# A change to a kernel

A Trainium2 kernel in Tile. Each change is traced through the code before it is run; then its result is given, and at the end why.

## The inputs

From the reference program:

~~~python
D_MODEL = 2048
BATCH = 1
SEQ = 256
DEPTH = 1
MIX_WIDTH = D_MODEL
RWKV_WIDTH = MIX_WIDTH // 2
RWKV_HEAD = 64
RWKV_HEADS = RWKV_WIDTH // RWKV_HEAD
DECAY_LORA = 64
AAA_LORA = 64
GATE_LORA = 160
RWKV_LN_EPS = 64e-5
ATT_WIDTH = MIX_WIDTH - RWKV_WIDTH
ATT_HEAD = 128
ATT_HEADS = ATT_WIDTH // ATT_HEAD
ATT_KV_HEADS = 2
IDX_HEADS = 16
IDX_HEAD = 64
TOPK_MAX = 256
Q_BLOCK = 128
ROPE_THETA = 500000.0
N_MEM = 256
CROSS_HEADS = 4
CROSS_HEAD = 128
D_FF = 4 * D_MODEL
NORM_EPS = 1e-5
RWKV_SPLITS = (RWKV_WIDTH, RWKV_WIDTH, RWKV_WIDTH, DECAY_LORA, AAA_LORA, GATE_LORA)
ATT_SPLITS = (ATT_WIDTH, ATT_KV_HEADS * ATT_HEAD, ATT_KV_HEADS * ATT_HEAD,
              IDX_HEADS * IDX_HEAD, IDX_HEAD, IDX_HEADS)
RWKV_COLS = sum(RWKV_SPLITS)
ATT_COLS = sum(ATT_SPLITS)
IN_COLS = RWKV_COLS + ATT_COLS
kernel_name = 'hybrid_rwkv7_dsa_block'
~~~

The reference program's inputs, by name, type and shape:

~~~text
x: float32 [1, 256, 2048]
mem: float32 [1, 256, 2048]
positions: int32 [1, 256]
norm_mix: float32 [1, 2048]
w_in: float32 [1, 2048, 6000]
rwkv_mu: float32 [1, 3360]
w_decay0: float32 [1, 1024]
w_decay_up: float32 [1, 64, 1024]
a0: float32 [1, 1024]
a_up: float32 [1, 64, 1024]
g_up: float32 [1, 160, 1024]
k_k: float32 [1, 1024]
k_a: float32 [1, 1024]
r_k: float32 [1, 16, 64]
lnx_w: float32 [1, 1024]
lnx_b: float32 [1, 1024]
w_mix_out: float32 [1, 2048, 2048]
norm_cross: float32 [1, 2048]
norm_mem: float32 [1, 2048]
w_q_cross: float32 [1, 2048, 512]
w_kv_cross: float32 [1, 2048, 1024]
w_o_cross: float32 [1, 512, 2048]
norm_mlp: float32 [1, 2048]
w_up: float32 [1, 2048, 8192]
w_down: float32 [1, 8192, 2048]
norm_final: float32 [2048]
~~~

## The kernel

This version passes the check below. Parts that the changes do not touch are left out, as marked.

~~~python
import math
from contextlib import ExitStack
import numpy as np
import concourse.bass as bass
import concourse.tile as tile
from concourse import mybir
# ... lines 7 to 12 stand in the diff
AX = mybir.AxisListType
PSUM = bass.MemoryType.PSUM
DRAM = bass.MemoryType.DRAM
P = 128
D = 2048
T = 256
NK = D // P
RW = 1024
HALF = 512
NG = 2
GJ = 4
C = 64
NCH = T // C
AH, AD, AKV = 8, 128, 2
IH, ID = 16, 64
NSEL = 64
CH = 4
# ... lines 30 to 49 left out
def _par_layout():
    off = 0
    for name, n in (("g_mix", NK), ("g_mem", NK), ("g_cross", NK), ("g_mlp", NK), ("mu", 27),
                    ("w0", 8), ("a0", 8), ("kk", 8), ("ka", 8), ("rk", 8), ("lw", 8), ("lb", 8),
                    ("ident", P), ("ones", P), ("gmask", P), ("scan", T), ("causal", P), ("freq", 16)):
        _PAR[name] = (off, n)
# ... lines 56 to 62 stand in the diff
def hybrid_block(ctx: ExitStack, tc: tile.TileContext, I, out, dbg=None):
    nc = tc.nc
    V, S, G, TE = nc.vector, nc.scalar, nc.gpsimd, nc.tensor
    const = ctx.enter_context(tc.tile_pool(name="const", bufs=1))
# ... lines 67 to 73 stand in the diff
            nc.sync.dma_start(dbg[name], ap)
    def s8(shape, name, dt=F32):
# ... lines 76 to 94 stand in the diff
        o, n = _PAR[name]
        if j is None:
            return par[:, o:o + n]
        return par[:, o + j:o + j + 1]
    ident, ones_b, gmask = pc("ident"), pc("ones"), pc("gmask")
    def stream(pack, i, n):
        raw = wpool.tile([P, 1024], F32, tag="raw", bufs=NRAW, name="raw")
        nc.sync.dma_start(raw[:, :n], pack[i][:, :n])
        hi = wpool.tile([P, 1024], F32R, tag="whi", bufs=NHL, name="whi")
# ... lines 104 to 107 left out
    def gemm(pack, ncol, kts, xt, blocks, nk=1, hook=None):
        nbank = 1 + max(b[3] for b in blocks)
        banks = [psg.tile([P, 512], F32, tag="g", name=f"gb{b}") for b in range(nbank)]
        for chunk, k in enumerate(range(0, kts, nk)):
            if hook and k in hook:
                hook[k]()
            n = min(nk, kts - k)
            hi, lo = stream(pack, chunk, n * ncol)
            for kind, col, w, bank, sel in blocks:
                for a in range(n):
# ... lines 118 to 124 stand in the diff
                        TE.matmul(o, wh, xh, start=st_, stop=False, skip_group_check=True)
                        TE.matmul(o, wh, xl, start=False, stop=False, skip_group_check=True)
                        TE.matmul(o, wl, xh, start=False, stop=last, skip_group_check=True)
                    else:
                        o = banks[bank][:, :w]
                        xh, xl = xh[:, sel * P:sel * P + P], xl[:, sel * P:sel * P + P]
# ... lines 131 to 157 stand in the diff
        u = const.tile([P, 2], F32, name=name + "u")
        V.tensor_reduce(v, ssp, axis=AX.X, op=ALU.add)
        V.tensor_scalar(v, v, 1.0 / D, EPS, op0=ALU.mult, op1=ALU.add)
        S.activation(u, v, AF.Sqrt)
        V.reciprocal(y, u)
        V.tensor_tensor(u, y, y, op=ALU.mult)
        V.tensor_tensor(u, u, v, op=ALU.mult)
        V.tensor_scalar(u, u, -0.5, 1.5, op0=ALU.mult, op1=ALU.add)
# ... lines 166 to 193 stand in the diff
    oka = const.tile([P, 8], F32, name="oka")
    lneps = const.tile([P, 1], F32, name="lneps")
    V.tensor_scalar(hw0, pc("w0"), 0.5, None, op0=ALU.mult)
    V.tensor_scalar(ha0, pc("a0"), 0.5, None, op0=ALU.mult)
# ... lines 198 to 201 left out
    nc.scalar.dma_start(lora, I["lora"])
    gup = s4([P, RW], "gup")
    nc.scalar.dma_start(gup, I["gup"][0:P])
    gup2 = s4([32, RW], "gup2")
    nc.scalar.dma_start(gup2, I["gup"][P:160])
    def shift_bank(bank, tiles):
# ... lines 208 to 227 stand in the diff
        for t_ in (sg, sg2):
            S.activation(t_, t_, AF.Tanh, scale=0.5)
            V.tensor_scalar(t_, t_, 0.5, 0.5, op0=ALU.mult, op1=ALU.add)
    def gates():
# ... lines 232 to 248 stand in the diff
                G.memset(vp[g][:, :, 0:C], 0.0)
                G.memset(vp[g][:, :, C + T:], 0.0)
                dst, base = vp[g][:, :, C:C + T], 16
            elif which == "k":
                kx[g] = s4([P, GJ, T], "kx")
                dst, base = kx[g], 8
            else:
                rx[g] = s4([P, GJ, T], "rx")
                dst, base = rx[g], 0
            for b in range(2):
                shift_bank(banks[hf * 2 + b],
                           [(P, base + g * GJ + b * 2 + h, dst[:, b * 2 + h, :]) for h in range(2)])
    st = {}
    c3 = lambda ap: ap.rearrange("p (c t) -> p c t", t=C)
    def rwkv_elem(g):
        AR = s8([P, NCH, GJ, 2, C], "AR")
        BK = s8([P, NCH, GJ, 2, C], "BK")
        bv = s4([P, GJ, T], "bv")
        PC = const.tile([P, NCH, GJ], F32, tag="PC", bufs=2, name="PC")
        st[g] = dict(AR=AR, BK=BK, bv=bv, PC=PC)
        for j in range(GJ):
# ... lines 270 to 307 stand in the diff
            S.activation(bv[:, j, :], bv[:, j, :], AF.Identity, bias=pc("lb", J))
            V.scalar_tensor_tensor(AR[:, :, j, 0, :], c3(k_), nkk[:, J:J + 1], Pp[:, :, 0:C],
                                   op0=ALU.mult, op1=ALU.mult)
            G.tensor_tensor(AR[:, :, j, 1, :], c3(r_), Pp[:, :, 1:], op=ALU.mult)
            G.tensor_tensor(a_, a_, Pi, op=ALU.mult)
            V.scalar_tensor_tensor(a_, k_, pc("kk", J), a_, op0=ALU.mult, op1=ALU.mult)
            for e in range(2):
# ... lines 315 to 328 stand in the diff
                              AR[half[e], c, j].rearrange("p a t -> p (a t)"), start=True, stop=True)
# ... lines 330 to 335 stand in the diff
                r = slice(32 * q, 32 * q + 32)
                G.tensor_copy(nd[r, 2 * i:2 * i + 2], Gm[i][r, :, e, :, 32 * b:32 * b + 32])
        ndd = dram.tile([4, NCH * GJ, 32, 32], F32, name=f"ndd{g}")
        for q in range(4):
            nc.sync.dma_start(ndd[q].rearrange("c s t -> s c t"),
                              nd[32 * q:32 * q + 32].rearrange("s c j t -> s (c j) t"))
        Nb = s4([64, 32, 32], "Nb")
# ... lines 343 to 349 stand in the diff
                                 BK[half[e], c + q // GJ, q % GJ].rearrange("p a t -> p (a t)"),
# ... lines 351 to 360 stand in the diff
            if w > 0:
# ... lines 362 to 367 stand in the diff
        ubd = Ub.rearrange("p s t -> p (s t)")
# ... lines 369 to 379 stand in the diff
        s["U"] = U
        for e in range(2):
            G.memset(U[64 * e + 32:64 * e + 64, :, 0:32], 0.0)
        for q in range(4):
# ... lines 384 to 395 stand in the diff
            for e in range(2):
                r1, r2 = rows[e]
                TE.matmul(p1[r2, q * 32:q * 32 + 32], Gm[c // 2][r1, c % 2, e, j, 32:64], ut[r1, q, :],
                          start=True, stop=True)
        for e in range(2):
            r2 = rows[e][1]
            V.tensor_copy(t1[r2].rearrange("p q t -> p (q t)"), p1[r2])
        for q in range(NCH * GJ):
            for e in range(2):
                r1, r2 = rows[e]
                TE.matmul(p2[r1, q * 32:q * 32 + 32], t1[r2, q, :], U[r2, q, 32:64],
                          start=True, stop=True)
# ... lines 408 to 413 stand in the diff
                G.tensor_copy(Gm[i][h, :, e, :, 0:C], AR[h, 2 * i:2 * i + 2, :, 0, :])
    def rwkv_state(g, yt):
        s = st[g]
        AR, Gms, bkt, X, U, PC, bv = (s[n] for n in ("AR", "Gm", "bkt", "X", "U", "PC", "bv"))
# ... lines 418 to 425 stand in the diff
        je = [(j, e) for j in range(GJ) for e in range(2)]
        for c in range(NCH):
            Gm = Gms[c // 2][:, c % 2]
            for e in range(2):
                if c == 0:
# ... lines 431 to 456 stand in the diff
                    V.tensor_tensor(Sn, src, Sp, op=ALU.add)
# ... lines 458 to 464 stand in the diff
                    TE.matmul(o, Sp[half[e], j, :], AR[half[e], c, j, 1, :], start=True, stop=False)
# ... lines 466 to 481 stand in the diff
            y3 = y.rearrange("p (j t) -> p j t", j=GJ)
            G.tensor_tensor(y3, y3, lwb[:, :, None].to_broadcast([P, GJ, C]), op=ALU.mult)
            ts_ = slice(c * C, c * C + C)
            G.tensor_tensor(y3, y3, bv[:, :, ts_], op=ALU.add)
# ... lines 486 to 491 stand in the diff
    def rope_tables():
        ang = const.tile([P, 2, 16], F32, name="ang")
        pf = const.tile([P, 2], F32, name="pf")
        V.tensor_copy(pf, pos_i)
        V.tensor_tensor(ang, pf[:, :, None].to_broadcast([P, 2, 16]),
                        pc("freq")[:, None, :].to_broadcast([P, 2, 16]), op=ALU.mult)
        magic = 12582912.0
        for w, shift in ((0, 0.25), (1, 0.0)):
            kq = const.tile([P, 2, 16], F32, name=f"kq{w}")
            r = const.tile([P, 2, 16], F32, name=f"rr{w}")
            V.tensor_scalar(kq, ang, 1.0 / TWO_PI, shift, op0=ALU.mult, op1=ALU.add)
            V.tensor_scalar(kq, kq, magic, None, op0=ALU.add)
            V.tensor_scalar(kq, kq, magic, None, op0=ALU.subtract)
            src = ang
            for part in PI_PARTS:
                V.scalar_tensor_tensor(r, kq, -part, src, op0=ALU.mult, op1=ALU.add)
                src = r
            if w == 0:
                V.tensor_scalar(r, r, math.pi / 2, None, op0=ALU.add)
            lim = 3.1415925
            V.tensor_scalar(r, r, lim, -lim, op0=ALU.min, op1=ALU.max)
            S.activation(sc[:, w], r, AF.Sin)
    att = {}
    def att_panel(i):
# ... lines 516 to 536 stand in the diff
            G.tensor_tensor(tv[3], x1, sn, op=ALU.mult)
            V.tensor_tensor(x1, tv[0], tv[1], op=ALU.subtract)
            V.tensor_tensor(x2, tv[2], tv[3], op=ALU.add)
# ... lines 540 to 580 stand in the diff
                    if h == 0:
                        V.tensor_scalar(acc[:, :n], rel[:, :n], w, None, op0=ALU.mult)
# ... lines 583 to 589 stand in the diff
                            fill=-1e30, base=0, channel_multiplier=1)
            for _ in range(NSEL // 8):
# ... lines 592 to 623 stand in the diff
                V.tensor_scalar(mx[:, 0:1], mx[:, 0:1], -scale, None, op0=ALU.mult)
                S.activation(sm[:, :n], sm[:, :n], AF.Exp, bias=mx[:, 0:1], scale=scale,
                             accum_out=mx[:, 1:2])
                V.reciprocal(mx[:, 1:2], mx[:, 1:2])
                V.tensor_scalar(sm[:, :n], sm[:, :n], mx[:, 1:2], None, op0=ALU.mult)
# ... lines 629 to 655 stand in the diff
        cv = s4([P, 2, 512], "cv")
        for b in range(2):
            V.tensor_tensor(ckT[:, 2 * b:2 * b + 2, :], banks[b].rearrange("p (n t) -> p n t", n=2),
                            rsm_bc[:, None, :].to_broadcast([P, 2, T]), op=ALU.mult)
# ... lines 660 to 688 stand in the diff
                q = pan * 2 + b
                dst = hres[q // 2][:, t, q % 2 * 512:q % 2 * 512 + 512]
# ... lines 691 to 708 stand in the diff
                        rsc_bc[:, None, :].to_broadcast([P, 2, T]), op=ALU.mult)
    oh = s4([P, CH, T], "coh", F32R)
# ... lines 711 to 770 stand in the diff
    nc.scalar.dma_start(gfin, bass.AP(tensor=I["gfin"].tensor, offset=I["gfin"].offset, ap=[[0, P], [1, D]]))
# ... lines 772 to 778 stand in the diff
def _chunks(w, nk=1):
    k, n = w.shape
    kt = k // P
    full = kt // nk * nk
    a = w[:full * P].reshape(full // nk, nk, P, n).transpose(0, 2, 1, 3).reshape(full // nk, P, nk * n)
# ... lines 784 to 790 left out
def _host(inputs):
    f = {k: np.asarray(v) for k, v in inputs.items()}
    A = {}
# ... lines 794 to 799 left out
    for i, pr in enumerate(RKV):
# ... lines 801 to 847 left out
def kernel(**inputs):
    import concourse.bacc as bacc
    from concourse.bass_utils import run_bass_kernel_spmd
    A = _host(inputs)
    nc = bacc.Bacc("TRN2", target_bir_lowering=False, num_devices=1)
    I = {k: nc.dram_tensor("in_" + k, a.shape, mybir.dt.from_np(a.dtype), kind="ExternalInput").ap()
# ... lines 854 to 859 left out
~~~

## The check

Each version is built for the chip and then run in the instruction-level simulator with its race detector on. The run must end, and the outputs must be finite and agree with the reference within bounds. A version can fail by a data race, a semaphore race, a deadlock, NaN or inf, wrong values, a read of memory that it has not written, or a refusal by the build. The simulator fills memory that was never written with NaN and refuses most reads of bytes that still belong to an earlier tile. Tile gives a tile its slot at its first write; tiles of one tag take their slots in the order in which the code first writes them, while other ready work may be reordered; a deadlock over slots is found when the kernel is built.

## Change 1, to the kernel above

~~~diff
--- before.py
+++ after.py
@@ -7,6 +7,7 @@
 from concourse._compat import with_exitstack
 F32 = mybir.dt.float32
 F32R = mybir.dt.float32r
+BF16 = mybir.dt.bfloat16
 I32 = mybir.dt.int32
 AF = mybir.ActivationFunctionType
 ALU = mybir.AluOpType
@@ -56,7 +57,7 @@
         off += n
     return off
 NPAR = _par_layout()
-N8, N4, N2, N1 = 12, 8, 6, 12
+N8, N4 = 12, 8
 NRAW, NHL = 4, 3
 RKV = ((("k", 0), ("r", 0)), (("v", 0),), (("k", 1), ("r", 1)), (("v", 1),))
 @with_exitstack
@@ -67,7 +68,7 @@
     wpool = ctx.enter_context(tc.tile_pool(name="wpool", bufs=1))
     sb = ctx.enter_context(tc.tile_pool(name="sb", bufs=1))
     psg = ctx.enter_context(tc.tile_pool(name="psg", bufs=4, space=PSUM))
-    pss = ctx.enter_context(tc.tile_pool(name="pss", bufs=4, space=PSUM))
+    pss = ctx.enter_context(tc.tile_pool(name="pss", bufs=2, space=PSUM))
     dram = ctx.enter_context(tc.tile_pool(name="dram", bufs=1, space=DRAM))
     def dump(name, ap):
         if dbg is not None and name in dbg:
@@ -76,19 +77,46 @@
         return sb.tile(shape, dt, tag="s8", bufs=N8, name=name)
     def s4(shape, name, dt=F32):
         return sb.tile(shape, dt, tag="s4", bufs=N4, name=name)
-    def s2(shape, name, dt=F32):
-        return sb.tile(shape, dt, tag="s2", bufs=N2, name=name)
-    def s1(shape, name, dt=F32):
-        return sb.tile(shape, dt, tag="s1", bufs=N1, name=name)
-    def small_ps(name="sps"):
-        t = pss.tile([P, 512], F32, tag="s", name=name)
-        return t
+    def tr1(shape, name, dt=F32):
+        return sb.tile(shape, dt, tag="r1", bufs=10, name=name)
+    def tr2(shape, name, dt=F32):
+        return sb.tile(shape, dt, tag="r2", bufs=2, name=name)
+    def td1(shape, name, dt=F32):
+        return sb.tile(shape, dt, tag="d1", bufs=6, name=name)
+    def td2(shape, name, dt=F32):
+        return sb.tile(shape, dt, tag="d2", bufs=2, name=name)
+    def psr(name):
+        return pss.tile([P, 512], F32, tag="r", bufs=2, name=name)
+    def psd(name):
+        return pss.tile([P, 512], F32, tag="d", bufs=2, name=name)
+    done, now = {}, [0.0]
+    def mark(key):
+        done[key] = now[0]
+    def run(*gens):
+        live = [[0.0, g, None] for g in gens]
+        while live:
+            ready = [e for e in live if e[2] is None or e[2] in done]
+            assert ready, [e[2] for e in live]
+            for e in ready:
+                if e[2] is not None:
+                    e[0] = max(e[0], done[e[2]])
+                    e[2] = None
+            e = min(ready, key=lambda e: e[0])
+            now[0] = e[0]
+            try:
+                r = next(e[1])
+            except StopIteration:
+                live.remove(e)
+                continue
+            if isinstance(r, str):
+                e[2] = r
+            else:
+                e[0] += r
     def load_half(name, key, q):
         t_ = s8([P, 2, 1024], f"{name}{q}")
         for t in range(2):
             nc.sync.dma_start(t_[:, t, :], I[key][t * P:(t + 1) * P, q * 1024:(q + 1) * 1024])
         return t_
-    x_tm = [load_half("x_tm", "x", q) for q in range(2)]
     par = const.tile([P, NPAR], F32, name="par")
     nc.scalar.dma_start(par, I["par"])
     def pc(name, j=None):
@@ -118,7 +146,7 @@
                     first, last = k + a == 0, k + a == kts - 1
                     c0 = a * ncol + col
                     wh, wl = hi[:, c0:c0 + w], lo[:, c0:c0 + w]
-                    xh, xl = xt[k + a]
+                    xh, xl = operand(xt, k + a)
                     if kind == "B":
                         o = banks[bank][:w, sel * T:sel * T + T]
                         st_ = first and sel == 0
@@ -131,27 +159,38 @@
                         TE.matmul(o, xh, wh, start=first, stop=False)
                         TE.matmul(o, xh, wl, start=False, stop=False)
                         TE.matmul(o, xl, wh, start=False, stop=last)
+            yield sum(b[2] if b[0] == "A" else T for b in blocks) * n * 3 * 0.000422
         return banks
+    def operand(xt, k):
+        if len(xt) > 2:
+            return xt[k]
+        h, l = xt[k // 8]
+        return h[:, k % 8, :], l[:, k % 8, :]
+    def now_(gen):
+        while True:
+            try:
+                next(gen)
+            except StopIteration as e:
+                return e.value
     def b_blocks(ms):
         return [("B", c, m, i // 2, i % 2) for i, (c, m) in enumerate(ms)]
     def a_blocks(n, w):
         return [("A", b * w, w, b * 2 + t, t) for b in range(n) for t in range(2)]
-    def transpose_in(src, gname, xt, k_lo, k_hi):
-        th = s8([P, 8, T], "xth", F32R)
-        tl = s8([P, 8, T], "xtl", F32R)
+    def transpose_in(src, gname, xt, k_lo, k_hi, src_k=0):
+        if k_lo % 8 == 0:
+            xt.append((s8([P, 8, T], "xth", F32R), s8([P, 8, T], "xtl", F32R)))
+        th, tl = xt[-1]
         for k in range(k_lo, k_hi, 2):
-            pt = small_ps("ptr")
+            pt = psd("ptr")
             for a in range(2):
                 for t in range(2):
-                    TE.transpose(pt[:, a * T + t * P:a * T + t * P + P],
-                                 src[(k + a) // 8][:, t, (k + a) % 8 * P:(k + a) % 8 * P + P], ident)
+                    TE.transpose(pt[:, a * T + t * P:a * T + t * P + P], src(t, k + a), ident)
             for a in range(2):
                 g = pc(gname, k + a)
                 pa = pt[:, a * T:a * T + T]
-                h, l = th[:, k + a - k_lo, :], tl[:, k + a - k_lo, :]
+                h, l = th[:, (k + a) % 8, :], tl[:, (k + a) % 8, :]
                 S.activation(h, pa, AF.Copy, scale=g)
                 V.scalar_tensor_tensor(l, pa, g, h.bitcast(F32), op0=ALU.mult, op1=ALU.subtract)
-                xt.append((h, l))
     def rs_from(ssp, name):
         v = const.tile([P, 2], F32, name=name + "v")
         y = const.tile([P, 2], F32, name=name + "y")
@@ -166,28 +205,26 @@
         V.tensor_tensor(y, y, u, op=ALU.mult)
         return y
     def rs_row(rs, name):
-        pt = small_ps("rsr")
+        pt = psd("rsr")
         for t in range(2):
             TE.transpose(pt[:, t * P:t * P + P], rs[:, t:t + 1].to_broadcast([P, P]), ident)
-        r = const.tile([P, T], F32, name=name)
+        r = const.tile([P, T], F32, tag="bc", bufs=2, name=name)
         V.tensor_copy(r, pt[:, :T])
         return r
     def sumsq(ap, acc):
-        scr = s2([P, 512], "scr")
+        scr = td1([P, 512], "scr", BF16)
         S.activation(scr, ap, AF.Square, accum_out=acc)
     def new_ssp(name):
         return const.tile([P, 2, 4], F32, name=name)
-    def sumsq_full(src, name):
-        ssp = new_ssp(name)
-        for t in range(2):
-            for q in range(4):
-                sumsq(src[q // 2][:, t, q % 2 * 512:q % 2 * 512 + 512], ssp[:, t, q:q + 1])
-        return ssp
     xt = []
-    transpose_in(x_tm, "g_mix", xt, 0, 8)
-    transpose_in(x_tm, "g_mix", xt, 8, 16)
-    rs_x = rs_from(sumsq_full(x_tm, "ssx"), "rsx")
-    rsx_bc = rs_row(rs_x, "rsx_bc")
+    ssx = new_ssp("ssx")
+    def x_quarter(q):
+        x_ = s8([P, 2, 512], "x_tm")
+        for t in range(2):
+            nc.sync.dma_start(x_[:, t, :], I["x"][t * P:(t + 1) * P, q * 512:(q + 1) * 512])
+        transpose_in(lambda t, k: x_[:, t, k % 4 * P:k % 4 * P + P], "g_mix", xt, 4 * q, 4 * q + 4)
+        for t in range(2):
+            sumsq(x_[:, t, :], ssx[:, t, q:q + 1])
     hw0 = const.tile([P, 8], F32, name="hw0")
     ha0 = const.tile([P, 8], F32, name="ha0")
     nkk = const.tile([P, 8], F32, name="nkk")
@@ -208,20 +245,25 @@
         n = len(tiles)
         m = max(t[0] for t in tiles)
         pt = sb.tile([P, 2, T + 1], F32, tag="pt", bufs=2, name="pt")
-        df = s2([P, 2, T], "df")
+        df = tr2([P, 2, T], "df")
         G.memset(pt[:m, :n, 0:1], 0.0)
         V.tensor_tensor(pt[:m, :n, 1:], bank[:m, :n * T].rearrange("p (n t) -> p n t", n=n),
-                        rsx_bc[:m, None, :].to_broadcast([m, n, T]), op=ALU.mult)
+                        nx["bc"][:m, None, :].to_broadcast([m, n, T]), op=ALU.mult)
         G.tensor_tensor(df[:m, :n], pt[:m, :n, :T], pt[:m, :n, 1:], op=ALU.subtract)
         for a, (mm, mu, o) in enumerate(tiles):
             V.scalar_tensor_tensor(o, df[:mm, a], pc("mu", mu)[:mm], pt[:mm, a, 1:],
                                    op0=ALU.mult, op1=ALU.add)
     lx = const.tile([P, T], F32, name="lx")
-    sg = s1([P, T], "sg")
-    sg2 = s1([32, T], "sg2")
-    gts = {}
+    sg = tr1([P, T], "sg")
+    sg2 = tr1([32, T], "sg2")
+    gts, nx = {}, {}
     def misc_panel():
-        banks = gemm(I["w_misc"], 288, NK, xt, b_blocks([(0, P), (P, P), (2 * P, 32)]), nk=3)
+        hook = {0: lambda: x_quarter(0)}
+        hook.update({k: (lambda q=q: x_quarter(q)) for q, k in ((1, 3), (2, 6), (3, 12))})
+        banks = yield from gemm(I["w_misc"], 288, NK, xt, b_blocks([(0, P), (P, P), (2 * P, 32)]), nk=3,
+                                hook=hook)
+        nx["rs"] = rs_from(ssx, "rsx")
+        nx["bc"] = rs_row(nx["rs"], "rsx_bc")
         shift_bank(banks[0], [(P, 24, lx), (P, 25, sg)])
         shift_bank(banks[1], [(32, 26, sg2)])
         S.activation(lx[0:64], lx[0:64], AF.Tanh)
@@ -232,17 +274,18 @@
         for g in range(NG):
             gts[g] = s4([P, GJ, T], "gt")
             for jj in range(0, GJ, 2):
-                gp = small_ps("gp")
+                gp = psr("gp")
                 for j in (jj, jj + 1):
                     J = g * GJ + j
                     o = gp[:, (j - jj) * T:(j - jj) * T + T]
                     TE.matmul(o, gup[:, J * P:J * P + P], sg, start=True, stop=False)
                     TE.matmul(o, gup2[:, J * P:J * P + P], sg2, start=False, stop=True)
                 S.activation(gts[g][:, jj:jj + 2, :].rearrange("p j t -> p (j t)"), gp, AF.Copy)
+                yield 1.7
     kx, rx, vp = {}, {}, {}
     def rkv_panel(i):
         n = len(RKV[i])
-        banks = gemm(I[f"w_rkv{i}"], n * 512, NK, xt, b_blocks([(b * P, P) for b in range(4 * n)]), nk=3 - n)
+        banks = yield from gemm(I[f"w_rkv{i}"], n * 512, NK, xt, b_blocks([(b * P, P) for b in range(4 * n)]), nk=3 - n)
         for hf, (which, g) in enumerate(RKV[i]):
             if which == "v":
                 vp[g] = s8([P, GJ, T + 2 * C], "vp")
@@ -270,38 +313,42 @@
             J = g * GJ + j
             k_, r_, v_ = kx[g][:, j, :], rx[g][:, j, :], vp[g][:, j, C:C + T]
             if j % 2 == 0:
-                zb = [small_ps("zw"), small_ps("za")]
+                zb = [psr("zw"), psr("za")]
                 for a in range(2):
                     for i in range(2):
                         h = slice(64 * i, 64 * i + 64)
                         TE.matmul(zb[i][:, a * T:a * T + T], lora[h, (J + a) * P:(J + a) * P + P], lx[h],
                                   start=True, stop=True)
-            zw, za = (b_[:, (j % 2) * T:(j % 2) * T + T] for b_ in zb)
-            lw = s1([P, T], "lw")
-            S.activation(lw, zw, AF.Tanh, bias=hw0[:, J:J + 1], scale=0.5)
+                pair = []
+                for a in range(2):
+                    lw, a_ = tr1([P, T], "lw"), tr1([P, T], "a_")
+                    S.activation(lw, zb[0][:, a * T:a * T + T], AF.Tanh, bias=hw0[:, J + a:J + a + 1],
+                                 scale=0.5)
+                    S.activation(a_, zb[1][:, a * T:a * T + T], AF.Tanh, bias=ha0[:, J + a:J + a + 1],
+                                 scale=0.5)
+                    pair.append((lw, a_))
+            lw, a_ = pair[j % 2]
             V.tensor_scalar(lw, lw, -0.5 * DEC, -0.5 * DEC, op0=ALU.mult, op1=ALU.add)
-            a_ = s1([P, T], "a_")
-            S.activation(a_, za, AF.Tanh, bias=ha0[:, J:J + 1], scale=0.5)
             V.tensor_scalar(a_, a_, 0.5, 0.5, op0=ALU.mult, op1=ALU.add)
-            cum = s1([P, T], "cum")
+            cum = tr1([P, T], "cum")
             V.tensor_tensor_scan(cum, pc("scan"), lw, 0.0, op0=ALU.mult, op1=ALU.add)
-            Pp = s1([P, NCH, C + 1], "Pp")
+            Pp = tr1([P, NCH, C + 1], "Pp")
             G.memset(Pp[:, :, 0:1], 1.0)
             S.activation(Pp[:, :, 1:], c3(cum), AF.Exp)
-            Pi = s1([P, T], "Pi")
+            Pi = tr1([P, T], "Pi")
             S.activation(Pi, cum, AF.Exp, scale=-1.0)
             G.tensor_copy(PC[:, :, j], Pp[:, :, C])
-            sq = s1([P, T], "sq")
+            sq = tr1([P, T], "sq")
             S.activation(sq, k_, AF.Square, scale=pc("kk", J))
-            kp = s1([P, T], "kp")
+            kp = tr1([P, T], "kp")
             V.tensor_scalar(kp, a_, pc("ka", J), oka[:, J:J + 1], op0=ALU.mult, op1=ALU.add)
             G.tensor_tensor(kp, kp, k_, op=ALU.mult)
-            rkk = s1([P, T], "rkk")
+            rkk = tr1([P, T], "rkk")
             V.scalar_tensor_tensor(rkk, r_, pc("rk", J), kp, op0=ALU.mult, op1=ALU.mult)
-            ss = small_ps("ss")
+            ss = psr("ss")
             TE.matmul(ss[:, :T], ones_b, sq, start=True, stop=True)
             TE.matmul(ss[:, T:], ones_b, rkk, start=True, stop=True)
-            inv = s1([P, T], "inv")
+            inv = tr1([P, T], "inv")
             V.tensor_scalar(inv, ss[:, :T], 1e-24, None, op0=ALU.max)
             V.reciprocal(inv, inv)
             V.tensor_tensor(bv[:, j, :], ss[:, T:], v_, op=ALU.mult)
@@ -315,14 +362,15 @@
                 h = slice(64 * e, 64 * e + 64)
                 V.tensor_tensor(BK[h, :, j, e, :], c3(a_)[h], c3(inv)[h], op=ALU.mult)
                 V.tensor_tensor(BK[h, :, j, 1 - e, :], c3(kp)[h], c3(Pi)[h], op=ALU.mult)
+            yield 7.0
     def rwkv_gram(g):
         s = st[g]
         AR, BK = s["AR"], s["BK"]
         Gm = [s8([P, 2, 2, GJ, P], f"Gm{i}") for i in range(2)]
-        nd = s2([P, NCH, GJ, 32], "nd")
+        nd = tr2([P, NCH, GJ, 32], "nd")
         half = [slice(0, 64), slice(64, 128)]
         for c in range(NCH):
-            pgs = [small_ps(f"pg{e}") for e in range(2)]
+            pgs = [psr(f"pg{e}") for e in range(2)]
             for j in range(GJ):
                 for e in range(2):
                     TE.matmul(pgs[e][:, j * P:j * P + P], BK[half[e], c, j].rearrange("p a t -> p (a t)"),
@@ -330,6 +378,7 @@
             for e in range(2):
                 V.tensor_tensor(Gm[c // 2][:, c % 2, e], pgs[e].rearrange("p (q t) -> p q t", t=P),
                                 gmask[:, None, :].to_broadcast([P, GJ, P]), op=ALU.mult)
+            yield 2.5
         for i in range(2):
             for q in range(4):
                 e, b = divmod(q, 2)
@@ -343,7 +392,7 @@
         nc.sync.dma_start(Nb.rearrange("p s t -> p (s t)"), ndd.rearrange("q c s t -> (q c) (s t)"))
         bkt = s8([P, 2, NCH, GJ, C], "bkt")
         for c in range(0, NCH, 2):
-            pbs = [small_ps(f"pb{e}") for e in range(2)]
+            pbs = [psr(f"pb{e}") for e in range(2)]
             for q in range(2 * GJ):
                 for e in range(2):
                     TE.transpose(pbs[e][:, q * C:q * C + C],
@@ -351,10 +400,11 @@
                                  ident[half[e], 64 * e:64 * e + 64])
             for e in range(2):
                 S.activation(bkt[:, e, c:c + 2].rearrange("p c j k -> p (c j k)"), pbs[e], AF.Copy)
+            yield 2.0
         X = s8([P, NCH, GJ, 2, C], "X")
         vpg = vp[g]
         for w in range(NCH + 1):
-            pv = small_ps("pv")
+            pv = psr("pv")
             for j in range(GJ):
                 TE.transpose(pv[:, j * P:j * P + P], vpg[:, j, w * C:w * C + P], ident)
             pv4 = pv.rearrange("p (j e v) -> p j e v", j=GJ, e=2)
@@ -362,6 +412,7 @@
                 S.activation(X[0:64, w - 1, :, 1, :], pv4[0:64, :, 1, :], AF.Copy)
             if w < NCH:
                 S.activation(X[64:128, w, :, 0, :], pv4[64:128, :, 0, :], AF.Copy)
+            yield 0.7
         s.update(Gm=Gm, bkt=bkt, X=X)
         Ub = s4([64, 32, 32], "Ub")
         V.tensor_copy(Ub, Nb)
@@ -369,11 +420,13 @@
         V.memset(bass.AP(tensor=ubd.tensor, offset=ubd.offset, ap=[list(ubd.ap[0]), [33, 32]]), 1.0)
         for j in range(1, 31):
             n = 31 - j
-            tmp = s1([64, 256], "tmp")
+            tmp = tr1([64, 256], "tmp")
             tv = tmp[:, :j * n].rearrange("p (s t) -> p s t", t=n)
             V.tensor_tensor(tv, Ub[:, 0:j, j:j + 1].to_broadcast([64, j, n]),
                             Nb[:, j:j + 1, j + 1:32].to_broadcast([64, j, n]), op=ALU.mult)
             V.tensor_tensor(Ub[:, 0:j, j + 1:32], Ub[:, 0:j, j + 1:32], tv, op=ALU.add)
+            if j % 4 == 0:
+                yield 2.0
         ubs = dram.tile([4, NCH * GJ, 32, 32], F32, name=f"ubs{g}")
         nc.sync.dma_start(ubs.rearrange("q c s t -> (q c) (s t)"), ubd)
         U = s4([P, NCH * GJ, C], "U")
@@ -384,12 +437,13 @@
             b = q % 2
             r = slice(32 * q, 32 * q + 32)
             nc.sync.dma_start(U[r, :, 32 * b:32 * b + 32], ubs[q].rearrange("c s t -> s c t"))
-        ut = s2([P, NCH * GJ, 32], "ut")
+        yield 8.0
+        ut = tr2([P, NCH * GJ, 32], "ut")
         for e in range(2):
             r = slice(64 * e, 64 * e + 32)
             V.transpose(ut[r], U[r, :, 0:32])
-        p1, p2 = small_ps("p1"), small_ps("p2")
-        t1 = s2([P, NCH * GJ, 32], "t1")
+        p1, p2 = psr("p1"), psr("p2")
+        t1 = tr2([P, NCH * GJ, 32], "t1")
         rows = [(slice(64 * e, 64 * e + 32), slice(64 * e + 32, 64 * e + 64)) for e in range(2)]
         for q in range(NCH * GJ):
             c, j = divmod(q, GJ)
@@ -408,6 +462,7 @@
         for e in range(2):
             r1 = rows[e][0]
             V.tensor_copy(U[r1, :, 32:64], p2[r1].rearrange("p (q t) -> p q t", t=32))
+        yield 3.0
         for i in range(2):
             for e in range(2):
                 h = slice(64 * e, 64 * e + 64)
@@ -418,8 +473,7 @@
         gt = gts[g]
         yh = s4([P, GJ, T], "yh", F32R)
         yl = s4([P, GJ, T], "yl", F32R)
-        for j in range(GJ):
-            yt.append((yh[:, j, :], yl[:, j, :]))
+        yt.append((yh, yl))
         Sp = None
         half = [slice(0, 64), slice(64, 128)]
         lwb = pc("lw")[:, g * GJ:g * GJ + GJ]
@@ -431,26 +485,28 @@
                     G.memset(X[half[e], 0, :, e, :], 0.0)
                 else:
                     V.tensor_copy(X[half[e], c, :, e, :], Sp[half[e]])
-            pr = small_ps("pr")
+            pr = psr("pr")
             for j, e in je:
                 TE.matmul(pr[half[e], j * C:j * C + C], Gm[:, e, j, 0:C], X[:, c, j, e, :],
                           start=True, stop=True)
-            rhs = s1([P, GJ, C], "rhs")
+            yield 1.5
+            rhs = tr1([P, GJ, C], "rhs")
             V.tensor_copy(rhs.rearrange("p j v -> p (j v)"), pr[:, :GJ * C])
-            pa = small_ps("pa")
+            pa = psr("pa")
             for j, e in je:
                 TE.matmul(pa[half[e], j * C:j * C + C], U[half[e], c * GJ + j, :], rhs[half[e], j, :],
                           start=True, stop=True)
             for e in range(2):
                 V.tensor_copy(X[half[e], c, :, e, :],
                               pa[half[e], :GJ * C].rearrange("p (j v) -> p j v", j=GJ))
+            yield 2.5
             Sn = None
             if c < NCH - 1:
-                pst = small_ps("pst")
+                pst = psr("pst")
                 for j, e in je:
                     TE.matmul(pst[half[e], j * C:j * C + C], bkt[:, e, c, j, :], X[:, c, j, e, :],
                               start=True, stop=True)
-                Sn = s1([P, GJ, C], "Sn")
+                Sn = tr1([P, GJ, C], "Sn")
                 src = pst[:, :GJ * C].rearrange("p (j v) -> p j v", j=GJ)
                 pcb = PC[:, c, :, None].to_broadcast([P, GJ, C])
                 if Sp is not None:
@@ -458,7 +514,8 @@
                     V.tensor_tensor(Sn, Sn, pcb, op=ALU.mult)
                 else:
                     V.tensor_tensor(Sn, src, pcb, op=ALU.mult)
-            py = small_ps("py")
+            yield 2.5
+            py = psr("py")
             for j, e in je:
                 o = py[half[e], j * C:j * C + C]
                 if Sp is not None:
@@ -466,16 +523,17 @@
                 TE.matmul(o, X[:, c, j, e, :], Gm[:, e, j, C:2 * C], start=Sp is None, stop=True)
             Sp = Sn
             n = GJ * C
-            y = s1([P, n], "y")
+            y = tr1([P, n], "y")
             S.activation(y, py[:, :n], AF.Copy)
-            pm = small_ps("pm")
+            pm = psr("pm")
             TE.matmul(pm[:, :n], ones_b, y, start=True, stop=True)
             V.scalar_tensor_tensor(y, pm[:, :n], -1.0 / C, y, op0=ALU.mult, op1=ALU.add)
-            sq = s1([P, n], "ysq")
+            yield 2.5
+            sq = tr1([P, n], "ysq")
             S.activation(sq, y, AF.Square)
-            pvv = small_ps("pvv")
+            pvv = psr("pvv")
             TE.matmul(pvv[:, :n], ones_b, sq, start=True, stop=True)
-            sd = s1([P, n], "ysd")
+            sd = tr1([P, n], "ysd")
             S.activation(sd, pvv[:, :n], AF.Sqrt, bias=lneps, scale=1.0 / C)
             V.reciprocal(sd, sd)
             V.tensor_tensor(y, y, sd, op=ALU.mult)
@@ -486,6 +544,7 @@
             V.tensor_tensor(y3, y3, gt[:, :, ts_], op=ALU.mult)
             S.activation(yh[:, :, ts_], y3, AF.Copy)
             V.tensor_tensor(yl[:, :, ts_], y3, yh[:, :, ts_].bitcast(F32), op=ALU.subtract)
+            yield 3.0
     pos_i = const.tile([P, 2], I32, name="pos_i")
     nc.scalar.dma_start(pos_i, I["pos"].rearrange("(t p) -> p t", p=P))
     sc = const.tile([P, 2, 2, 16], F32, name="sc")
@@ -516,21 +575,22 @@
         name, w = (("qi", 512), ("kv", 296), ("q", 512))[i]
         dst = s8([P, 2, 2 * w], "p_" + name)
         att[name] = dst
-        banks = gemm(I[f"w_att{i}"], 2 * w, NK, xt, a_blocks(2, w))
+        banks = yield from gemm(I[f"w_att{i}"], 2 * w, NK, xt, a_blocks(2, w))
         for b in range(2):
             for t in range(2):
                 o, src = dst[:, t, b * w:(b + 1) * w], banks[b * 2 + t][:, :w]
                 if t == 0:
-                    S.activation(o, src, AF.Copy, scale=rs_x[:, t:t + 1])
+                    S.activation(o, src, AF.Copy, scale=nx["rs"][:, t:t + 1])
                 else:
-                    V.tensor_scalar(o, src, rs_x[:, t:t + 1], None, op0=ALU.mult)
+                    V.tensor_scalar(o, src, nx["rs"][:, t:t + 1], None, op0=ALU.mult)
     def rope(blk, nh, hd, half, step):
         for t in range(2):
             b = blk[:, t].rearrange("p (h d) -> p h d", d=hd)
             x1, x2 = b[:, :, 0:half], b[:, :, half:2 * half]
             cs = sc[:, 0, t, 0:16:step][:, None, :].to_broadcast([P, nh, half])
             sn = sc[:, 1, t, 0:16:step][:, None, :].to_broadcast([P, nh, half])
-            tv = [s1([P, nh, half], f"rt{i}") for i in range(4)]
+            tv = [sb.tile([P, 128], F32, tag="rt", bufs=4, name=f"rt{i}")[:, :nh * half].rearrange(
+                "p (h d) -> p h d", d=half) for i in range(4)]
             V.tensor_tensor(tv[0], x1, cs, op=ALU.mult)
             G.tensor_tensor(tv[1], x2, sn, op=ALU.mult)
             V.tensor_tensor(tv[2], x2, cs, op=ALU.mult)
@@ -540,41 +600,43 @@
     def tr(dst, srcs):
         for h in range(0, len(srcs), 2):
             m = min(2, len(srcs) - h)
-            pt = small_ps("ptd")
+            pt = psd("ptd")
             for a in range(m):
                 for t in range(2):
                     TE.transpose(pt[:, a * T + t * P:a * T + t * P + P], srcs[h + a][:, t, :], ident)
             S.activation(dst[:, h:h + m, :].rearrange("p h t -> p (h t)"), pt[:, :m * T], AF.Copy)
+            yield 1.0
     def dsa_qi():
         rope(att["qi"], IH, ID, 8, 2)
+        yield 3.0
         att["qiT"] = s8([P, IH // 2, T], "qiT")
-        tr(att["qiT"], [att["qi"][:, :, i * P:i * P + P] for i in range(IH // 2)])
+        yield from tr(att["qiT"], [att["qi"][:, :, i * P:i * P + P] for i in range(IH // 2)])
     def dsa_kv():
         pk = att["kv"]
         rope(pk[:, :, 0:256], AKV, AD, 16, 1)
         rope(pk[:, :, 512:576], 1, ID, 8, 2)
-        ki2 = s1([P, 2, 2, ID], "ki2")
+        ki2 = td1([P, 2, 2, ID], "ki2")
         for a in range(2):
             G.tensor_copy(ki2[:, :, a, :], pk[:, :, 512:576])
         wi = const.tile([P, 2, IH], F32, name="wi")
         V.tensor_scalar(wi, pk[:, :, 576:592], IH ** -0.5 * ID ** -0.5, None, op0=ALU.mult)
         kT = s4([P, 3, T], "kT")
-        tr(kT, [pk[:, :, i * P:i * P + P] for i in range(2)] + [ki2.rearrange("p t a d -> p t (a d)")])
+        yield from tr(kT, [pk[:, :, i * P:i * P + P] for i in range(2)] + [ki2.rearrange("p t a d -> p t (a d)")])
         qiT = att["qiT"]
         neg = []
         for t in range(2):
             n = (t + 1) * P
             per = 512 // n
-            acc = s1([P, T], "acc")
+            acc = td1([P, T], "acc")
             order = [h for g in range(0, IH, 2 * per) for q in range(2) for h in range(g + q, g + 2 * per, 2)]
             for h0 in range(0, IH, per):
                 hs = order[h0:h0 + per]
-                ps = small_ps("psi")
+                ps = psd("psi")
                 for a, h in enumerate(hs):
                     r = slice(64 * (h % 2), 64 * (h % 2) + 64)
                     TE.matmul(ps[:, a * n:a * n + n], qiT[r, h // 2, t * P:t * P + P], kT[r, 2, :n],
                               start=True, stop=True)
-                rel = s2([P, 512], "rel")
+                rel = td2([P, 512], "rel")
                 S.activation(rel, ps, AF.Relu)
                 for a, h in enumerate(hs):
                     w = wi[:, t, h:h + 1]
@@ -583,7 +645,8 @@
                     else:
                         V.scalar_tensor_tensor(acc[:, :n], rel[:, a * n:a * n + n], w, acc[:, :n],
                                                op0=ALU.mult, op1=ALU.add)
-            wk = s1([P, T], "wk")
+                yield 1.3
+            wk = td1([P, T], "wk")
             if t:
                 G.tensor_copy(wk[:, :P], acc[:, :P])
             G.affine_select(wk[:, t * P:n], acc[:, t * P:n], pattern=[[-1, P]], compare_op=ALU.is_ge,
@@ -592,32 +655,32 @@
                 m8 = const.tile([P, 8], F32, tag="m8", bufs=2, name="m8")
                 V.max(m8, wk[:, :n])
                 V.match_replace(wk[:, :n], m8, wk[:, :n], -3e38)
-            ng = s1([P, T], "ng")
+            ng = td1([P, T], "ng")
             V.tensor_scalar(ng[:, :n], wk[:, :n], -2e30, None, op0=ALU.is_lt)
             V.tensor_tensor(ng[:, t * P:n], ng[:, t * P:n], pc("causal"), op=ALU.mult)
             V.tensor_scalar(ng[:, :n], ng[:, :n], 1.0, 1e30, op0=ALU.subtract, op1=ALU.mult)
             neg.append(ng)
+            yield 6.0
         att.update(neg=neg, kT=kT)
     def dsa_att(yt):
         yh = s8([P, AH, T], "oh", F32R)
         yl = s8([P, AH, T], "ol", F32R)
-        for h in range(AH):
-            yt.append((yh[:, h, :], yl[:, h, :]))
+        yt.append((yh, yl))
         neg, kT, pk = att["neg"], att["kT"], att["kv"]
         rope(att["q"], AH, AD, 16, 1)
         qT = s8([P, AH, T], "qT")
-        tr(qT, [att["q"][:, :, i * P:i * P + P] for i in range(AH)])
+        yield from tr(qT, [att["q"][:, :, i * P:i * P + P] for i in range(AH)])
         scale = AD ** -0.5
         for h in range(AH):
             kv = h // (AH // AKV)
-            pT = small_ps("pTp")
-            ps = small_ps("psq")
+            pT = psd("pTp")
+            ps = psd("psq")
             os_ = [ps[:, 0:P], ps[:, P:P + T]]
             for t in range(2):
                 TE.matmul(os_[t], qT[:, h, t * P:t * P + P], kT[:, kv, :(t + 1) * P], start=True, stop=True)
             for t in range(2):
                 n = (t + 1) * P
-                sm = s1([P, T], "sm")
+                sm = td1([P, T], "sm")
                 mx = const.tile([P, 2], F32, tag="mx", bufs=4, name="mx")
                 V.tensor_tensor(sm[:, :n], os_[t], neg[t][:, :n], op=ALU.add)
                 V.tensor_reduce(mx[:, 0:1], sm[:, :n], axis=AX.X, op=ALU.max)
@@ -629,27 +692,28 @@
                 TE.transpose(pT[:, t * P:t * P + P], sm[:, 0:P], ident)
                 if t:
                     TE.transpose(pT[:, T:T + P], sm[:, P:T], ident)
-            pr = s2([P, 384], "prT")
+            pr = td2([P, 384], "prT")
             S.activation(pr, pT[:, :384], AF.Copy)
-            po = small_ps("po")
+            po = psd("po")
             vv = pk[:, :, 256 + kv * P:256 + kv * P + P]
             TE.matmul(po[:, :T], vv[:, 0], pr[:, :T], start=True, stop=False, skip_group_check=True)
             TE.matmul(po[:, P:T], vv[:, 1], pr[:, T:], start=False, stop=True, skip_group_check=True)
             S.activation(yh[:, h, :], po[:, :T], AF.Copy)
             V.tensor_tensor(yl[:, h, :], po[:, :T], yh[:, h, :].bitcast(F32), op=ALU.subtract)
+            yield 5.0
     ck = {}
     def mem_kv():
         ssp = new_ssp("ssm")
         mt = []
         def half(q):
             m_ = load_half("mem_tm", "mem", q)
-            transpose_in([m_, m_], "g_mem", mt, 8 * q, 8 * q + 8)
+            transpose_in(lambda t, k: m_[:, t, k % 8 * P:k % 8 * P + P], "g_mem", mt, 8 * q, 8 * q + 8)
             for t in range(2):
                 for i in range(2):
                     sumsq(m_[:, t, i * 512:i * 512 + 512], ssp[:, t, 2 * q + i:2 * q + i + 1])
         blocks = b_blocks([(i * P, P) for i in range(4)]) + [("A", 512, 512, 2 + t, t) for t in range(2)]
         half(0)
-        banks = gemm(I["w_kv"], 1024, NK, mt, blocks, hook={8: lambda: half(1)})
+        banks = yield from gemm(I["w_kv"], 1024, NK, mt, blocks, hook={6: lambda: half(1)})
         rs_m = rs_from(ssp, "rsm")
         rsm_bc = rs_row(rs_m, "rsm_bc")
         ckT = s4([P, CH, T], "ckT")
@@ -660,29 +724,39 @@
         for t in range(2):
             S.activation(cv[:, t, :], banks[2 + t], AF.Copy, scale=rs_m[:, t:t + 1])
         ck.update(k=ckT, v=cv)
-    rope_tables()
     yr, ya = [], []
-    misc_panel()
-    rkv_panel(0)
-    gates()
-    rkv_panel(1)
-    rwkv_elem(0)
-    att_panel(1)
-    rwkv_gram(0)
-    att_panel(0)
-    rwkv_state(0, yr)
-    rkv_panel(2)
-    dsa_qi()
-    rkv_panel(3)
-    rwkv_elem(1)
-    dsa_kv()
-    att_panel(2)
-    rwkv_gram(1)
-    rwkv_state(1, yr)
-    dsa_att(ya)
-    mem_kv()
-    ckT, cv = ck["k"], ck["v"]
-    hres = [load_half("hres", "x", q) for q in range(2)]
+    def g_stream():
+        yield from misc_panel()
+        yield from rkv_panel(0)
+        yield from gates()
+        yield from rkv_panel(1)
+        mark("r0")
+        rope_tables()
+        yield from att_panel(1)
+        mark("kv")
+        yield from att_panel(0)
+        mark("qi")
+        yield from rkv_panel(2)
+        yield from rkv_panel(3)
+        mark("r1")
+        yield from att_panel(2)
+        mark("q")
+        yield from mem_kv()
+        yield from mix_att()
+    def r_stream():
+        for g in range(NG):
+            yield f"r{g}"
+            yield from rwkv_elem(g)
+            yield from rwkv_gram(g)
+            yield from rwkv_state(g, yr)
+    def d_stream():
+        yield "qi"
+        yield from dsa_qi()
+        yield from dsa_kv()
+        yield "q"
+        yield from dsa_att(ya)
+        mark("ya")
+    hres = []
     def add_res(banks, pan, ssp=None):
         for b in range(2):
             for t in range(2):
@@ -691,18 +765,26 @@
                 V.tensor_tensor(dst, dst, banks[b * 2 + t], op=ALU.add)
                 if ssp is not None:
                     sumsq(dst, ssp[:, t, q:q + 1])
-    for pan in range(2):
-        add_res(gemm(I[f"w_mixa{pan}"], 1024, 8, ya, a_blocks(2, 512)), pan)
+    def mix_att():
+        yield "ya"
+        hres.extend(load_half("hres", "x", q) for q in range(2))
+        for pan in range(2):
+            add_res((yield from gemm(I[f"w_mixa{pan}"], 1024, 8, ya, a_blocks(2, 512))), pan)
+    def h_blk(t, k):
+        return hres[k // 8][:, t, k % 8 * P:k % 8 * P + P]
+    run(g_stream(), r_stream(), d_stream())
+    yr4 = [tuple(a[:, j, :] for a in y) for y in yr for j in range(GJ)]
+    ckT, cv = ck["k"], ck["v"]
     ssp1 = new_ssp("ssp1")
     ct = []
     for pan in range(2):
-        add_res(gemm(I[f"w_mixr{pan}"], 1024, 8, yr, a_blocks(2, 512)), pan, ssp1)
-        transpose_in(hres, "g_cross", ct, pan * 8, pan * 8 + 8)
+        add_res(now_(gemm(I[f"w_mixr{pan}"], 1024, 8, yr4, a_blocks(2, 512))), pan, ssp1)
+        transpose_in(h_blk, "g_cross", ct, pan * 8, pan * 8 + 8)
     for t in range(2):
         dump(f"h1_{t}", hres[t])
+    banks = now_(gemm(I["w_q"], 512, NK, ct, b_blocks([(i * P, P) for i in range(4)]), nk=2))
     rs_c = rs_from(ssp1, "rsc")
     rsc_bc = rs_row(rs_c, "rsc_bc")
-    banks = gemm(I["w_q"], 512, NK, ct, b_blocks([(i * P, P) for i in range(4)]), nk=2)
     cqT = s4([P, CH, T], "cqT")
     for b in range(2):
         V.tensor_tensor(cqT[:, 2 * b:2 * b + 2, :], banks[b].rearrange("p (n t) -> p n t", n=2),
@@ -711,60 +793,60 @@
     ol = s4([P, CH, T], "col", F32R)
     cscale = 128 ** -0.5
     for h in range(CH):
-        ps = small_ps("psc")
+        ps = psr("psc")
         for t in range(2):
             TE.matmul(ps[:, t * T:t * T + T], cqT[:, h, t * P:t * P + P], ckT[:, h, :],
                       start=True, stop=True)
         mx = const.tile([P, 4], F32, tag="cmx", bufs=2, name="cmx")
         V.tensor_reduce(mx[:, 0:2], ps.rearrange("p (t n) -> p t n", t=2), axis=AX.X, op=ALU.max)
         V.tensor_scalar(mx[:, 0:2], mx[:, 0:2], -cscale, None, op0=ALU.mult)
-        pr = s2([P, 2, T], "cpr")
+        pr = tr2([P, 2, T], "cpr")
         for t in range(2):
             S.activation(pr[:, t], ps[:, t * T:t * T + T], AF.Exp, bias=mx[:, t:t + 1], scale=cscale,
                          accum_out=mx[:, 2 + t:3 + t])
         V.reciprocal(mx[:, 2:4], mx[:, 2:4])
         for t in range(2):
             V.tensor_scalar(pr[:, t], pr[:, t], mx[:, 2 + t:3 + t], None, op0=ALU.mult)
-        pT = small_ps("pcT")
+        pT = psd("pcT")
         for m in range(2):
             for t in range(2):
                 TE.transpose(pT[:, m * T + t * P:m * T + t * P + P], pr[:, t, m * P:m * P + P], ident)
-        prT = s2([P, 512], "cprT")
+        prT = td2([P, 512], "cprT")
         S.activation(prT, pT, AF.Copy)
-        po = small_ps("pco")
+        po = psr("pco")
         for m in range(2):
             TE.matmul(po[:, :T], cv[:, m, h * P:h * P + P], prT[:, m * T:m * T + T],
                       start=m == 0, stop=m == 1)
         S.activation(oh[:, h, :], po[:, :T], AF.Copy)
         V.tensor_tensor(ol[:, h, :], po[:, :T], oh[:, h, :].bitcast(F32), op=ALU.subtract)
-    ot_ = [(oh[:, h, :], ol[:, h, :]) for h in range(CH)]
+    ot_ = [(oh, ol)]
     ssp2 = new_ssp("ssp2")
     ft = []
     for pan in range(2):
-        add_res(gemm(I[f"w_o{pan}"], 1024, CH, ot_, a_blocks(2, 512)), pan, ssp2)
-        transpose_in(hres, "g_mlp", ft, pan * 8, pan * 8 + 8)
+        add_res(now_(gemm(I[f"w_o{pan}"], 1024, CH, ot_, a_blocks(2, 512))), pan, ssp2)
+        transpose_in(h_blk, "g_mlp", ft, pan * 8, pan * 8 + 8)
     for t in range(2):
         dump(f"h2_{t}", hres[t])
-    rs_f = rs_from(ssp2, "rsf")
-    rsf_bc = rs_row(rs_f, "rsf_bc")
     ssp3 = new_ssp("ssp3")
     ngrp = DFF // MLP_G
     for grp in range(ngrp):
-        bk = gemm(I["w_up"][grp], 1024, NK, ft, b_blocks([(i * P, P) for i in range(8)]))
+        bk = now_(gemm(I["w_up"][grp], 1024, NK, ft, b_blocks([(i * P, P) for i in range(8)])))
+        if grp == 0:
+            rs_f = rs_from(ssp2, "rsf")
+            rsf_bc = rs_row(rs_f, "rsf_bc")
         uh = s8([P, 8, T], "uh", F32R)
         ul = s8([P, 8, T], "ul", F32R)
         for b in range(4):
-            u = s2([P, 2, T], "u")
+            u = tr2([P, 2, T], "u")
             V.scalar_tensor_tensor(u, bk[b].rearrange("p (n t) -> p n t", n=2), 0.0,
                                    rsf_bc[:, None, :].to_broadcast([P, 2, T]), op0=ALU.max, op1=ALU.mult)
-            u2 = s2([P, 2, T], "u2")
+            u2 = td2([P, 2, T], "u2")
             S.activation(u2, u, AF.Square)
             ks = slice(2 * b, 2 * b + 2)
             S.activation(uh[:, ks], u2, AF.Copy)
             V.tensor_tensor(ul[:, ks], u2, uh[:, ks].bitcast(F32), op=ALU.subtract)
-        ut_ = [(uh[:, i, :], ul[:, i, :]) for i in range(8)]
         for pan in range(2):
-            dn = gemm(I["w_dn"][grp * 2 + pan], 1024, 8, ut_, a_blocks(2, 512))
+            dn = now_(gemm(I["w_dn"][grp * 2 + pan], 1024, 8, [(uh, ul)], a_blocks(2, 512)))
             add_res(dn, pan, ssp3 if grp == ngrp - 1 else None)
     rs_o = rs_from(ssp3, "rso")
     gfin = s8([P, D], "gfin")
@@ -772,7 +854,7 @@
     for q in range(4):
         for t in range(2):
             qs = slice(q * 512, q * 512 + 512)
-            ot = s2([P, 512], "ot")
+            ot = td2([P, 512], "ot")
             V.scalar_tensor_tensor(ot, hres[q // 2][:, t, q % 2 * 512:q % 2 * 512 + 512], rs_o[:, t:t + 1], gfin[:, qs],
                                    op0=ALU.mult, op1=ALU.mult)
             nc.sync.dma_start(out[t * P:(t + 1) * P, qs], ot)
~~~

### Trace

1. Hunks in order.
- `BF16` is added; `N2`, `N1` go.
- `pss` becomes tags "r" and "d", two banks each; helpers `tr1` (10), `tr2` (2), `td1` (6), `td2` (2) replace `s1`/`s2`; `run`/`mark` interleave generators.
- `x_tm` as two s8 tiles goes. `gemm` becomes a generator that reads operands by `operand`.
- `transpose_in` takes a callable and fills s8 pairs; `rs_row` uses tag "bc", 2 bufs; `sumsq` writes a bf16 scratch.
- `x_quarter` runs from hooks in `misc_panel`; `nx` holds `rs` and `bc`.
- `rwkv_elem` evacuates `zb` for both j of a pair at once.
- gram, state, rope, tr, dsa and mem code get tags and yields; the `mem_kv` hook moves from 8 to 6.
- The driver becomes three streams; `rs_c` and `rs_f` move after their gemms.

2. PSUM total: "g" 4 banks, "r" 2, "d" 2, which is 8 banks of 2 KiB. It fits exactly.

3. SBUF delta in bytes. Removed: 6*2048 + 12*1056 (the largest s1 is `Pp`, 4*65*4, padded to a multiple of 32) + 4 row tiles of 1024 = 29056. Added: 10*1056 + 2*2048 + 6*1024 + 2*2048 + 4*512 + 2*1024 = 28992. The total falls by 64, so space is no new question. A bf16 `scr` of 512 is 1024 bytes and fits a d1 slot; rope's largest `nh * half` is 128, the width of "rt".

4. Is each xt block written before the misc gemm reads it? Chunks start at 0, 3, 6, 9, 12, 15. Quarter 0 (k 0..3) precedes chunk 0..2; quarter 1 (4..7) runs at 3; quarter 2 (8..11) at 6, ahead of k=8; quarter 3 (12..15) at 12. `if k_lo % 8 == 0` appends a pair at quarters 0 and 2, so `xt[k // 8]` exists at k=8. The hook precedes the reads in code.

5. `operand` by caller: `xt`, `mt`, `ct`, `ft` hold two pairs; `ya`, `ot_`, `[(uh, ul)]` hold one pair with kts at most 8. `yr` holds two pairs of only four blocks, for which `k // 8` would be wrong, but `yr4` expands it to 8 entries and `len(xt) > 2` takes `xt[k]`. The indices agree.

6. Stream times, from the yields. misc ends at 15.6, rkv0 57, gates 64, rkv1 84.6 (r0), att1 108.6, att0 150 (qi), rkv2 191.6, rkv3 212 (r1), att2 254 (q), mem 295. R: elem0 84.6..112.6, gram0 to 155, state0 to 203, elem1 212..240, gram1 to 283, state1 to 331. D: 150..187, then 254..298 (ya). g waits on "ya", and d marks it without needing g again, so the `assert ready` holds.

7. Does s8 (12 slots) close on itself? Group 0: four xt, `vp`, `AR`, `BK`, `p_kv`, two `Gm`, `bkt`, `X` = 12. Then `BK` is freed after the `pbs` transposes and `vp` after `pv`; `p_qi` and `qiT` take those. State0 writes no new s8, so it ends and frees five.

8. Group 1: xt 4, `p_kv`, `vp`, `AR`, `BK`, two `Gm`, `bkt` = 11, `p_q` the twelfth. Once att2's matmuls end, xt's four go to `mem_tm0`, its pair and `qT`; `X` takes `BK`'s. Then `oh`, `ol` and `mem_tm1` take those of `mem_tm0`, `p_q` and `vp`. At time 269 the second memory pair finds none free.

9. Is that a deadlock? The two "d" banks can be held by `pt` of half(1), whose `S.activation(h, pa, ...)` lacks a slot, while dsa heads 3..7 need "d" later in code order. So `qT` and `p_kv` cannot be counted on. But `AR`, `Gm`, `bkt`, `X` are freed by state1, which uses only `psr`, `tr1` and s4 tiles. This way out hinges on s4.

10. s4 (8 slots), taking `lora` as one although its line is left out: lora, gup, gup2, kx, rx, gts0, gts1, bv. `Nb`, `Ub`, `U` follow into gup, gup2 (freed by gates) and kx. Then `kT`, `yh`, `yl` make lora, gts0, gts1, bv, U, kT, yh, yl = 8. `kx1`, `rx1`, `bv1` wait for state0, which needs no further s4; meanwhile rkv2 holds its "g" banks and `df`, neither of which state0 uses. elem1 frees lora, kx1, rx1 for `Nb1`, `Ub1`, `U1`. `yh1`, `yl1` are first written at about 292, before `ckT` at 295, and take those of `Nb1`, `Ub1`. State1 therefore needs nothing from D or mem, and step 9 is a stall that ends.

11. r1, ten slots: lw0, a0, lw1, a1, cum, Pp, Pi, sq, kp, rkk, then `inv` as eleventh. `lw0` is last read by the scan that writes `cum`, so a slot is free; in j=1 `cum` of j=0 has been read by `Pi`. sg, sg2 end in gates. State tiles pass serially.

12. "r" banks: `zw`, `za` are both read by the pair's four activations before `ss` needs one; those write r1 tiles only. `p1`, `p2` are two, `t1` reads p1. r2: `ut` and `t1` fill both slots and depend on no `df`. d1: two `ng` stay live, leaving four for `sm` and `scr`. "bc": `rsc_bc` reuses `rsx_bc`, last read at rkv3; `rsf_bc` reuses `rsm_bc`, last read for `ckT`.

13. Is the bf16 `scr` legal? It is an SBUF output of ScalarE, never read; `accum_out` stays fp32, and the Trainium skill's activation-tables page says the accumulator adds the fp32 results. So the sums keep their precision. Whether the builder objects to the narrow main output is not printed.

14. Moved reads: `nx["rs"]` is set at the end of misc, before any shift or att panel. `rs_c` and `rs_f` come after all `sumsq` of `ssp1`, `ssp2`; `rsf_bc` is set at grp 0 before `u`. `h_blk` for pan reads `hres[pan]` after that pan's `add_res`, and both mixa panels precede it.

15. Do the yields break an accumulation? Only g_stream uses "g" banks, so between two chunks no other matmul enters them. By the Trainium skill's PSUM page a first matmul clears only its own bank, and live tiles never share one. Pairs on different row halves, `zb[i]` and `pbs[e]`, still write separate banks; a rotated bank waits for its reader.

16. Weighing: no certain fault appears. The riskiest place is the second memory pair holding "d" banks while s8 is full, closed by state1's independence (`pr = psr("pr")` and its s4 slots). The remaining doubt is a slot cycle through hidden s4 lines or the builder's view of `scr`. The forecast is a pass.

Verdict before the run: it passes the check (chance of passing: 81 in 100).

### Result

The version passed the check.

## Why change 1 passed

A near version deadlocked:

~~~text
DeadlockException: Deadlock detected!
Tile pt_3307 (needed by I-3309, InstMemset from kernel.py::249) is waiting for a slot of tag 'pt' (without tag= or offset=, a tile's tag is its name) of pool 'sb' (bufs=2); all of that tag's slots are held by pt_3292, pt_3299.
Tile ss_1297 (needed by I-1298, InstMatmult from kernel.py::345) is waiting for a slot of tag 'r' of pool 'pss' (bufs=2); all of that tag's slots are held by za_1271, zw_1270.
Tile gb0_1705 (needed by I-1715, InstMatmult from kernel.py::159) is waiting for a slot of tag 'g' of pool 'psg' (bufs=4); all of that tag's slots are held by gb0_1244, gb1_1245, gb2_1246, gb3_1247.
[cut]
~~~

From that version to this one:

~~~diff
--- before.py
+++ after.py
@@ -320,10 +320,14 @@
                         TE.matmul(zb[i][:, a * T:a * T + T], lora[h, (J + a) * P:(J + a) * P + P], lx[h],
                                   start=True, stop=True)
-            zw, za = (b_[:, (j % 2) * T:(j % 2) * T + T] for b_ in zb)
-            lw = tr1([P, T], "lw")
-            S.activation(lw, zw, AF.Tanh, bias=hw0[:, J:J + 1], scale=0.5)
+                pair = []
+                for a in range(2):
+                    lw, a_ = tr1([P, T], "lw"), tr1([P, T], "a_")
+                    S.activation(lw, zb[0][:, a * T:a * T + T], AF.Tanh, bias=hw0[:, J + a:J + a + 1],
+                                 scale=0.5)
+                    S.activation(a_, zb[1][:, a * T:a * T + T], AF.Tanh, bias=ha0[:, J + a:J + a + 1],
+                                 scale=0.5)
+                    pair.append((lw, a_))
+            lw, a_ = pair[j % 2]
             V.tensor_scalar(lw, lw, -0.5 * DEC, -0.5 * DEC, op0=ALU.mult, op1=ALU.add)
-            a_ = tr1([P, T], "a_")
-            S.activation(a_, za, AF.Tanh, bias=ha0[:, J:J + 1], scale=0.5)
             V.tensor_scalar(a_, a_, 0.5, 0.5, op0=ALU.mult, op1=ALU.add)
             cum = tr1([P, T], "cum")
~~~

The break was closest in `rwkv_elem`. Tag "r" of `pss` has two banks, and `zb = [psr("zw"), psr("za")]` takes both. `ss = psr("ss")` can be written only after one of them has had its last read.

In the near version the j=1 halves were read by activations issued in the next trip. Their outputs `lw` and `a_` are r1 tiles, first written after `inv` of j=0. `inv` is computed from `ss`, and `ss` waits for `zw` or `za`. Tile fixes the order of first writes within a tag, so the cycle cannot be reordered away. The message shows this edge: `ss_1297` waits on tag 'r', held by `za_1271` and `zw_1270`. The waits of `gb0_1705` and `pt_3307` are likely knock-on; the cut message does not link them.

Here `for a in range(2):` reads both halves into `pair` before any `ss`. Ten r1 tiles precede `inv`, and `lw` of j=0 is dead after the scan, so `inv` gets a slot. The kernel before the change kept the late read, but one tag had four banks, so `zw`, `za` and `ss` fitted together.

The rule is the stated first-write rule of Tile, plus the bank counts in the code.

On a chip. No chip run of this version is shown, and a pass in the simulator leaves that open.

The trace in hindsight. Step 12 decided it: both `zb` banks are read by four activations before `ss`. Step 11 completes it by finding a slot for `inv`; neither spelled out the order lw, `inv` that made the late read fatal. Step 16 ranked the second memory pair as the riskier place, while the near version's message names 'r'. Recounted: 29056 against 28992 bytes, the stream times, the s8 and s4 tallies, ten r1 tiles before `inv`. Step 10 rested on the left-out `lora` line, and step 13 left the builder's view of bf16 `scr` open. The pass settles both doubts of step 16: no slot cycle, and `scr` is accepted.

To carry over. When a shared PSUM tag is split into smaller ones, check for each tile read across loop trips whether the next tile of its tag is needed before the last read, and whether that read's output tile is queued behind a result of that next tile.
